# A change to a kernel

A Trainium2 kernel in Tile for eight cores. Each change is traced through the code before it is run; then its result is given, and at the end why.

## The inputs

From the reference program:

~~~python
D_MODEL = 1024
BATCH = 1
SEQ = 512
DEPTH = 1
SB_HEADS = 16
SB_HEAD_DIM = 64
SB_WIDTH = SB_HEADS * SB_HEAD_DIM
CONV_CHANNELS = D_MODEL
CONV_WIDTH = 31
D_FF = 2816
Q_BLOCK = 128
N_SUBLAYERS = 3
N_MOD = 3
MACARON_WEIGHT = 0.5
DEEPNORM_ALPHA = (2.0 * DEPTH) ** 0.25
DEEPNORM_BETA = (8.0 * DEPTH) ** -0.25
LN_EPS = 1e-5
IN_SPLITS = (SB_WIDTH, SB_WIDTH, SB_WIDTH, CONV_CHANNELS, CONV_CHANNELS, D_MODEL, D_MODEL)
IN_WIDTH = sum(IN_SPLITS)
kernel_name = "hybrid_stickbreak_conformer_macaron_deepnorm_adaln"
_first_inputs = setup_float32
~~~

The reference program's inputs, by name, type and shape, before any split over the cores:

~~~text
x: bfloat16 [1, 512, 1024]
c: bfloat16 [1, 1024]
w_ada: bfloat16 [1, 1024, 9216]
b_ada: bfloat16 [1, 9216]
ffn1_w_gu: bfloat16 [1, 1024, 5632]
ffn1_w_down: bfloat16 [1, 2816, 1024]
ln1_g: bfloat16 [1, 1024]
ln1_b: bfloat16 [1, 1024]
w_in: bfloat16 [1, 1024, 7168]
w_sb_out: bfloat16 [1, 1024, 1024]
conv_w: bfloat16 [1, 31, 1024]
conv_b: bfloat16 [1, 1024]
conv_ln_g: bfloat16 [1, 1024]
conv_ln_b: bfloat16 [1, 1024]
w_conv_out: bfloat16 [1, 1024, 1024]
w_out: bfloat16 [1, 1024, 1024]
ln2_g: bfloat16 [1, 1024]
ln2_b: bfloat16 [1, 1024]
ffn2_w_gu: bfloat16 [1, 1024, 5632]
ffn2_w_down: bfloat16 [1, 2816, 1024]
ln3_g: bfloat16 [1, 1024]
ln3_b: bfloat16 [1, 1024]
~~~

## The kernel

This version passes the check below.

~~~python
from concourse import mybir
import concourse.bass as bass
F32 = mybir.dt.float32
BF = mybir.dt.bfloat16
I32 = mybir.dt.int32
ACT = mybir.ActivationFunctionType
ALU = mybir.AluOpType
RG = [list(range(8))]
ALPHA = 2.0 ** 0.25
EPS = 1e-5
C = 256
NC = 2
COLS8 = ("core_a", "core_b", "hbm")
MMB = 4
ATB = 4
def input_shard_spec():
    return {
        "c": (None, COLS8),
        "w_ada": (None, COLS8, None),
        "ffn1_w_down": (None, COLS8, None),
        "ffn2_w_down": (None, COLS8, None),
        "conv_w": (None, None, COLS8),
        "conv_b": (None, COLS8),
    }
def kernel(tc, ins, outs):
    nc = tc.nc
    out = outs[0]
    with (
        tc.sbuf_pool(name="wts", bufs=1) as wp,
        tc.sbuf_pool(name="big", bufs=1) as bp,
        tc.sbuf_pool(name="tmp", bufs=2) as tp,
        tc.psum_pool(name="ps", bufs=4) as pp,
    ):
        G(nc, tc, ins, out, wp, bp, tp, pp).run()
def advance(g, n=1):
    for _ in range(n):
        next(g, None)
def drain(g):
    for _ in g:
        pass
def weave(main, *sides):
    for i, _ in enumerate(main):
        for at, g, n in sides:
            if at == i:
                advance(g, n)
def mix(*turns):
    left = [[g, n] for g, n in turns]
    while any(n for _, n in left):
        for t in left:
            if t[1]:
                advance(t[0])
                t[1] -= 1
class G:
    def __init__(self, nc, tc, ins, out, wp, bp, tp, pp):
        self.nc, self.tc, self.ins, self.out = nc, tc, ins, out
        self.wp, self.bp, self.tp, self.pp = wp, bp, tp, pp
        self.trig = {}
    def mm(self, shape, dt=F32):
        return self.pp.tile(shape, dt, name="mm", tag="mm", bufs=MMB)
    def att(self, shape, dt=F32):
        return self.pp.tile(shape, dt, name="att", tag="att", bufs=ATB)
    def bc(self, ap2, n):
        return ap2.unsqueeze(2).to_broadcast([ap2.shape[0], ap2.shape[1], n])
    def run(self):
        tc, bp = self.tc, self.bp
        recv = {}
        def rt(name, shape, dt=BF):
            recv[name] = bp.tile(shape, dt, name=name)
        rt("mA", [128, 8, 16], F32)
        rt("mB", [128, 8, 24], F32)
        rt("mC", [128, 8, 32], F32)
        for c in range(NC):
            rt(f"rs{c}", [128, 2, 8, 128])
            rt(f"u2{c}", [128, 8, 8, 32])
            rt(f"ca{c}", [128, 8, 32])
            rt(f"gt{c}", [128, 8, 64])
            rt(f"at{c}", [128, 8, 32])
        bufs = [t[:] for t in recv.values()]
        recv = {n: t[:].rearrange("p r b t -> p r (b t)") if n[0] == "u" else t[:] for n, t in recv.items()}
        for c in range(NC):
            rs, u = recv.pop(f"rs{c}"), recv[f"u2{c}"]
            recv[f"u3{c}"] = u
            for h in range(2):
                recv[f"rs1{c}{h}"] = recv[f"rs2{c}{h}"] = rs[:, h]
                recv[f"o{c}{h}"] = u[64 * h : 64 * h + 64]
        names = list(recv)
        with tc.collective(replica_groups=RG, shared_outs=bufs, sems=len(names)) as cc:
            self.cc = cc
            self.recv = recv
            self.sem = dict(zip(names, cc.sems))
            E = mybir.EngineType
            with tc.manual_schedule(engines={E.PE, E.Activation, E.DVE, E.Pool, E.SP}):
                self.body()
    def send(self, name, src, pattern, a2a):
        dst = self.recv[name]
        kw = {"rearrange": pattern} if a2a else {"repeat": pattern}
        inc = self.cc.remote_dma_broadcast_einops(dst, src, remote_sem=self.sem[name], **kw)
        self.trig[name] = self.cc.last_trigger
        self.cc.wait_inc(self.sem[name], inc, acquire=[dst])
    def preload(self, f):
        t = self.tp.tile([128, 1], F32, name="pl", tag="pl")
        self.nc.scalar.activation(t[:], self.onesm[:, 0:1], f)
    def warm(self, n):
        ps = self.mm([128, 128])
        for _ in range(n):
            self.nc.tensor.matmul(ps[:], lhsT=self.ident[:], rhs=self.ident[:], start=True, stop=True)
    def behind(self, load, name):
        t = self.trig[name]
        t = getattr(t, "ins", t)
        self.tc.add_manual_dep(
            load.ins, t.name, mybir.DependencyInfo(mybir.DependencyClass.Sync, mybir.DependencyReason.DATA), reason="gate"
        )
    def consts(self):
        nc, bp = self.nc, self.bp
        self.ident = bp.tile([128, 128], BF, name="ident")
        nc.gpsimd.memset(self.ident[:], 1.0)
        nc.gpsimd.affine_select(
            out=self.ident[:], in_=self.ident[:], pattern=[[-1, 128]], compare_op=ALU.is_equal,
            fill=0.0, base=0, channel_multiplier=1,
        )
        self.nones = bp.tile([128, 128], BF, name="nones")
        nc.gpsimd.memset(self.nones[:], -1.0)
        self.hbuf = bp.tile([128, 30 + 512], BF, name="hbuf")
        nc.gpsimd.memset(self.hbuf[:, 0:30], 0.0)
        self.onesm = bp.tile([128, 128], BF, name="onesm")
        nc.gpsimd.memset(self.onesm[:], 1.0 / 1024.0)
        self.ntri = bp.tile([128, 128], BF, name="ntri")
        nc.gpsimd.affine_select(
            out=self.ntri[:], in_=self.nones[:], pattern=[[-1, 128]], compare_op=ALU.is_ge,
            fill=0.0, base=0, channel_multiplier=1,
        )
        self.negm = bp.tile([128, 128], BF, name="negm")
        nc.gpsimd.memset(self.negm[:], -1e30)
        nc.gpsimd.affine_select(
            out=self.negm[:], in_=self.negm[:], pattern=[[-1, 128]], compare_op=ALU.is_ge,
            fill=0.0, base=0, channel_multiplier=1,
        )
    def loads_first(self):
        nc, wp, bp, ins = self.nc, self.wp, self.bp, self.ins
        self.wada = wp.tile([128, 72, 128], BF, name="wada", tag="early1")
        self.wf = self.wada[:].rearrange("p a b -> p (a b)")
        nc.sync.dma_start(out=self.wf[:, 0:2048], in_=ins["w_ada"][0][:, 0:2048])
        self.cT = bp.tile([128, 1], BF, name="cT")
        nc.scalar.dma_start(out=self.cT[:], in_=ins["c"].rearrange("o p -> p o"))
        self.xu = wp.tile([128, 8192], BF, name="xu", tag="early2")
        self.x = self.xu[:, 0:4096].rearrange("p (b d) -> p b d", b=4)
        self.u1 = self.xu[:, 4096:8192].rearrange("p (b d) -> p b d", b=8)
        self.xr = ins["x"][0].rearrange("(b p) d -> p b d", p=128)
        nc.sync.dma_start(out=self.x[:, 0:2, :], in_=self.xr[:, 0:2, :])
        self.va = bp.tile([72, 128], BF, name="va")
        nc.scalar.dma_start(out=self.va[:], in_=ins["b_ada"][0].rearrange("(i f) -> i f", i=72))
        self.pid = nc.sync.partition_id()
        self.wgu, self.wd = {}, {}
        self.load_gu(1, 0)
        self.vcw = bp.tile([32, 128], BF, name="vcw")
        self.vln = bp.tile([64, 128], BF, name="vln")
    LNV = ["ln1_g", "ln1_b", "ln2_g", "ln2_b", "conv_ln_g", "conv_ln_b", "ln3_g", "ln3_b"]
    def load_vecs(self, eng, a, b):
        for n in range(a, b):
            eng.dma_start(
                out=self.vln[8 * n : 8 * n + 8, :], in_=self.ins[self.LNV[n]][0].rearrange("(k p) -> k p", p=128)
            )
    def load_gu(self, n, j):
        nc, pid = self.nc, self.pid
        if j == 0:
            self.wgu[n] = self.wp.tile([128, 8, 2, 352], BF, name=f"wgu{n}", tag="wgu")
        src = self.ins[f"ffn{n}_w_gu"][0].rearrange("(k p) (j f) -> p k j f", p=128, j=2)
        return nc.sync.dma_start(out=self.wgu[n][:, :, j, :], in_=src[:, :, j, bass.ds(pid * 352, 352)])
    def load_d(self, n):
        nc = self.nc
        w = self.wd[n] = self.wp.tile([128, 3, 1024], BF, name=f"wd{n}", tag="wd")
        src = self.ins[f"ffn{n}_w_down"][0]
        r = nc.sync.dma_start(out=w[:, 0:2, :], in_=src[0:256, :].rearrange("(k p) d -> p k d", p=128))
        nc.sync.dma_start(out=w[0:96, 2, :], in_=src[256:352, :])
        return r
    def load_ada(self, a, b):
        return self.nc.sync.dma_start(out=self.wf[:, 128 * a : 128 * b], in_=self.ins["w_ada"][0][:, 128 * a : 128 * b])
    def load_win(self, cols):
        src = self.ins["w_in"][0].rearrange("(k p) (i f) -> p k i f", p=128, i=7)
        o = self.pid * 128
        return [
            self.nc.sync.dma_start(out=self.win[:, :, i, :], in_=src[:, :, i, bass.ds(o, 128)]) for i in cols
        ]
    def load_sq(self, name, tag, half):
        if half == 0:
            self.wo[name] = self.wp.tile([128, 8, 1024], BF, name=name, tag=tag)
        w = self.wo[name]
        src = self.ins[name][0].rearrange("(k p) f -> p k f", p=128)
        r = [
            self.nc.sync.dma_start(out=w[:, k : k + 2, :], in_=src[:, k : k + 2, :])
            for k in range(4 * half, 4 * half + 4, 2)
        ]
        return r[0]
    def mods_part(self, name, i0, n):
        nc, bp = self.nc, self.bp
        ps = self.mm([128, n])
        for i in range(n):
            nc.tensor.matmul(ps[:, i : i + 1], lhsT=self.wada[:, i0 + i, :], rhs=self.scT[:], start=True, stop=True)
        part = bp.tile([128, n], F32, name="part" + name)
        nc.vector.tensor_copy(part[:], ps[:])
        self.send(name, part[:], "R p i -> S p R i", False)
    def mods_sum(self, name, i0, n):
        nc, bp = self.nc, self.bp
        red = bp.tile([128, n], F32, name="red" + name)
        nc.vector.tensor_reduce(
            out=red[:], in_=self.recv[name].rearrange("p r i -> p i r"), op=ALU.add, axis=mybir.AxisListType.X
        )
        mod = bp.tile([128, n // 8, 8], F32, name="mod" + name)
        nc.vector.tensor_tensor(
            out=mod[:].rearrange("p i f -> p (i f)"), in0=red[:], in1=self.bada[:, i0 : i0 + n], op=ALU.add
        )
        return mod
    def t8(self, name):
        return self.bp.tile([128, 8], F32, name=name)
    def vec(self, n):
        return self.vln_t[:, 8 * n : 8 * n + 8]
    def fold(self, nm, n, sh, sc):
        nc, t8, vec = self.nc, self.t8, self.vec
        g, b, s = t8(f"G{nm}"), t8(f"B{nm}"), t8(f"s{nm}")
        nc.vector.tensor_scalar(out=s[:], in0=sc, scalar1=1.0, scalar2=None, op0=ALU.add)
        nc.vector.tensor_tensor(out=g[:], in0=vec(n), in1=s[:], op=ALU.mult)
        nc.vector.tensor_tensor(out=b[:], in0=vec(n + 1), in1=s[:], op=ALU.mult)
        nc.vector.tensor_tensor(out=b[:], in0=b[:], in1=sh, op=ALU.add)
        ag, ab = t8(f"ag{nm}"), t8(f"ab{nm}")
        nc.vector.tensor_scalar(out=ag[:], in0=vec(n), scalar1=ALPHA, scalar2=None, op0=ALU.mult)
        nc.vector.tensor_scalar(out=ab[:], in0=vec(n + 1), scalar1=ALPHA, scalar2=None, op0=ALU.mult)
        return g[:], b[:], ag[:], ab[:]
    def scaled(self, name, ap, f):
        t = self.t8(name)
        self.nc.vector.tensor_scalar(out=t[:], in0=ap, scalar1=f, scalar2=None, op0=ALU.mult)
        return t[:]
    def xstage(self, c, evac):
        nc = self.nc
        pss = []
        for f2 in range(4):
            ps = self.att([128, 2, C], BF)
            for i in range(2):
                fb = 2 * f2 + i
                for b in range(2):
                    nc.tensor.transpose(
                        ps[:, i, 128 * b : 128 * b + 128], self.x[:, 2 * c + b, 128 * fb : 128 * fb + 128], self.ident[:]
                    )
            pss.append(ps)
            if c == 0:
                yield
        for f2, ps in enumerate(pss):
            for i in range(2):
                fb = 2 * f2 + i
                o = self.u1[:, fb, C * c : C * c + C]
                if evac[fb] == "D":
                    nc.vector.tensor_scalar(
                        out=o, in0=ps[:, i], scalar1=self.sc1p[:, fb : fb + 1], scalar2=self.sh1[:, fb : fb + 1],
                        op0=ALU.mult, op1=ALU.add,
                    )
                else:
                    nc.scalar.activation(
                        o, ps[:, i], ACT.Identity, bias=self.sh1[:, fb : fb + 1], scale=self.sc1p[:, fb : fb + 1]
                    )
            if c == 1:
                yield
    def xown(self):
        nc, bp = self.nc, self.bp
        ps = self.mm([128, 8, 64], BF)
        for fb in range(8):
            nc.tensor.transpose(ps[:, fb, :], self.xo[:, 128 * fb : 128 * fb + 128], self.ident[0:64, 0:64])
        self.xoT = bp.tile([128, 8, 64], BF, name="xoT")
        nc.scalar.copy(self.xoT[:], ps[:])
    def ffn(self, n, c, rhs, gs, evac):
        nc = self.nc
        wgu, wd = self.wgu[n], self.wd[n]
        hT = self.tp.tile([128, 3, C], BF, name=f"hT{n}", tag="hT")
        sas = []
        for j in range(2):
            for m in range(3):
                M = 128 if m < 2 else 96
                p = self.mm([128, C])
                for k in range(8):
                    nc.tensor.matmul(
                        p[:M, :], lhsT=wgu[:, k, j, 128 * m : 128 * m + M], rhs=rhs(k), start=(k == 0), stop=(k == 7)
                    )
                if j == 0:
                    sa = self.tp.tile([128, C], F32, name="sa", tag="sa", bufs=4)
                    nc.scalar.activation(sa[:M, :], p[:M, :], ACT.Silu)
                    sas.append(sa)
                else:
                    nc.vector.tensor_tensor(out=hT[:M, m, :], in0=sas[m][:M, :], in1=p[:M, :], op=ALU.mult)
                yield
        snd = self.tp.tile([128, 2, 8, 4, 32], BF, name="snd", tag="snd")
        for fb in range(8):
            ps = self.mm([128, C])
            for k in range(3):
                K = 128 if k < 2 else 96
                nc.tensor.matmul(
                    ps[:], lhsT=wd[:K, k, 128 * fb : 128 * fb + 128], rhs=hT[:K, k, :], start=(k == 0), stop=(k == 2)
                )
            pv = ps[:].rearrange("p (s t) -> p s t", t=32)
            g = gs()
            if evac[fb] == "A":
                nc.scalar.activation(snd[:, fb // 4, :, fb % 4, :], pv, ACT.Copy, scale=g[:, fb : fb + 1])
            else:
                nc.vector.tensor_scalar(
                    out=snd[:, fb // 4, :, fb % 4, :], in0=pv, scalar1=g[:, fb : fb + 1], scalar2=None, op0=ALU.mult
                )
            if fb % 4 == 3:
                h = fb // 4
                self.send(f"rs{n}{c}{h}", snd[:, h].rearrange("p s b t -> p s (b t)"), "R p S f -> S p R f", True)
            yield
    def pre_norm(self, n, c, add):
        nc, tp = self.nc, self.tp
        ps = self.mm([128, 8, 32])
        pre = tp.tile([128, 8, 32], F32, name="pre", tag="pre")
        pb = tp.tile([128, 2, 8, 32], BF, name="pb", tag="pb")
        for h in range(2):
            fb = slice(4 * h, 4 * h + 4)
            r = self.recv[f"rs{n}{c}{h}"]
            for k in range(8):
                nc.tensor.matmul(
                    ps[:, fb, :].rearrange("p b t -> p (b t)"), lhsT=self.ident[:], rhs=r[:, k, :],
                    start=(k == 0), stop=(k == 7),
                )
            add(fb, ps[:, fb], pre[:, fb])
            nc.scalar.activation(pb[:, 1, fb], pre[:, fb], ACT.Square)
            nc.vector.tensor_copy(pb[:, 0, fb], pre[:, fb])
            yield
        return pre, pb
    def norm(self, pre, pb, g, b, odt, root=False, halves=False):
        nc, tp = self.nc, self.tp
        st = self.mm([128, 2, 32])
        if pre.dtype == BF:
            for i, src in ((0, pre), (1, pb[:, 1])):
                for fb in range(8):
                    nc.tensor.matmul(st[:, i, :], lhsT=self.onesm[:], rhs=src[:, fb, :], start=(fb == 0), stop=(fb == 7))
        else:
            for fb in range(8):
                nc.tensor.matmul(st[:], lhsT=self.onesm[:], rhs=pb[:, :, fb, :], start=(fb == 0), stop=(fb == 7))
        V = nc.vector
        def sm(name):
            return tp.tile([128, 32], F32, name=name, tag=name)
        s = tp.tile([128, 2, 32], F32, name="st", tag="st")
        V.tensor_copy(s[:], st[:])
        yield
        m2, v, y, t = sm("m2"), sm("v"), sm("y"), sm("t")
        V.tensor_tensor(out=m2[:], in0=s[:, 0, :], in1=s[:, 0, :], op=ALU.mult)
        yield
        d = tp.tile([128, 8, 32], F32, name="d", tag="d")
        V.scalar_tensor_tensor(out=v[:], in0=s[:, 1, :], scalar=EPS, in1=m2[:], op0=ALU.add, op1=ALU.subtract)
        yield
        if not root:
            V.tensor_tensor(out=d[:], in0=pre[:], in1=s[:, 0, :].unsqueeze(1).to_broadcast([128, 8, 32]), op=ALU.subtract)
            yield
        V.tensor_scalar(out=v[:], in0=v[:], scalar1=EPS, scalar2=None, op0=ALU.max)
        yield
        dg = tp.tile([128, 8, 32], F32, name="dg", tag="dg")
        if root:
            nc.gpsimd.tensor_tensor(
                out=d[:], in0=pre[:], in1=s[:, 0, :].unsqueeze(1).to_broadcast([128, 8, 32]), op=ALU.subtract
            )
            nc.gpsimd.tensor_tensor(out=dg[:], in0=d[:], in1=self.bc(g, 32), op=ALU.mult)
            nc.scalar.activation(t[:], v[:], ACT.Sqrt)
            V.reciprocal(out=y[:], in_=t[:])
            yield
        else:
            V.tensor_scalar(
                out=y[:].bitcast(I32), in0=v[:].bitcast(I32), scalar1=-0.5, scalar2=float(0x5F3759DF),
                op0=ALU.mult, op1=ALU.add,
            )
            yield
            V.tensor_tensor(out=dg[:], in0=d[:], in1=self.bc(g, 32), op=ALU.mult)
            yield
            for _ in range(2):
                V.tensor_tensor(out=t[:], in0=y[:], in1=y[:], op=ALU.mult)
                yield
                V.scalar_tensor_tensor(out=t[:], in0=t[:], scalar=-0.5, in1=v[:], op0=ALU.mult, op1=ALU.mult)
                yield
                V.scalar_tensor_tensor(out=y[:], in0=t[:], scalar=1.5, in1=y[:], op0=ALU.add, op1=ALU.mult)
                yield
        rb = y[:].unsqueeze(1).to_broadcast([128, 8, 32])
        o = tp.tile([128, 8, 32], odt, name="no", tag="no" + str(odt))
        for fb in (slice(0, 4), slice(4, 8)) if halves else (slice(0, 8),):
            n = fb.stop - fb.start
            V.tensor_tensor(out=dg[:, fb], in0=dg[:, fb], in1=y[:].unsqueeze(1).to_broadcast([128, n, 32]), op=ALU.mult)
            if not halves:
                yield
            V.tensor_tensor(out=o[:, fb], in0=dg[:, fb], in1=self.bc(b[:, fb], 32), op=ALU.add)
        return o, d, rb
    def ln_resid(self, c, pre, pb, tabs, uname, store):
        nc, tp = self.nc, self.tp
        g, b, ag, ab = tabs
        u, d, rb = yield from self.norm(pre, pb, g, b, BF)
        self.send(f"{uname}{c}", u[:].rearrange("p b t -> p (b t)"), "R p f -> S p R f", False)
        yield
        ax = tp.tile([128, 8, 32], F32, name="ax" + uname, tag="ax" + uname)
        nc.gpsimd.tensor_tensor(out=ax[:], in0=d[:], in1=rb, op=ALU.mult)
        nc.gpsimd.tensor_tensor(out=ax[:], in0=ax[:], in1=self.bc(ag, 32), op=ALU.mult)
        nc.gpsimd.tensor_tensor(out=ax[:], in0=ax[:], in1=self.bc(ab, 32), op=ALU.add)
        store[c] = ax
    def ln1(self, c):
        def add(fb, ps, out):
            self.nc.vector.scalar_tensor_tensor(
                out=out, in0=self.xoT[:, fb, 32 * c : 32 * c + 32], scalar=ALPHA, in1=ps, op0=ALU.mult, op1=ALU.add
            )
        pre, pb = yield from self.pre_norm(1, c, add)
        yield from self.ln_resid(c, pre, pb, self.t2, "u2", self.ax1)
        yield
    def win_step(self, c, which):
        nc = self.nc
        u = self.recv[f"u2{c}"].rearrange("p r (b t) -> p r b t", t=32)
        cols = slice(C * c, C * c + C)
        for w in which:
            if w == "t":
                pvt = self.mm([128, 2, 128], BF)
                for tb in range(2):
                    nc.tensor.transpose(pvt[:, tb, :], vT[:, 128 * tb : 128 * tb + 128], self.ident[:])
                nc.vector.tensor_copy(self.vt[:, 2 * c : 2 * c + 2, :], pvt[:])
                continue
            ps = self.mm([128, C])
            i = "qkvabGH".index(w)
            for k in range(8):
                nc.tensor.matmul(ps[:], lhsT=self.win[:, k, i, :], rhs=u[:, :, k, :], start=(k == 0), stop=(k == 7))
            if w == "b":
                th = self.tp.tile([128, C], F32, name="th", tag="th")
                nc.scalar.activation(th[:], ps[:], ACT.Tanh, scale=0.5)
            elif w == "a":
                nc.vector.scalar_tensor_tensor(
                    out=self.hbuf[:, 30 + C * c : 30 + C * c + C], in0=th[:], scalar=1.0, in1=ps[:],
                    op0=ALU.add, op1=ALU.mult,
                )
            elif w == "q":
                nc.vector.tensor_scalar(
                    out=self.qT[:, cols], in0=ps[:], scalar1=0.125, scalar2=None, op0=ALU.mult
                )
            elif w == "k":
                nc.vector.tensor_copy(self.kT[:, cols], ps[:])
            elif w == "v":
                vT = self.tp.tile([128, C], BF, name="vT", tag="vT")
                nc.vector.tensor_copy(vT[:], ps[:])
            else:
                j = "GH".index(w)
                if j == 0:
                    gs = self.tp.tile([128, 8, 2, 32], BF, name="gs", tag="gs")
                nc.scalar.activation(gs[:, :, j, :], ps[:].rearrange("p (s t) -> p s t", t=32), ACT.Tanh, scale=0.5)
                if j == 1:
                    self.send(f"gt{c}", gs[:].rearrange("p s j t -> p (s j t)"), "R p (S f) -> S p R f", True)
            yield
    def taps(self, c, js):
        acc = self.acc[c] = self.tp.tile([128, C], F32, name="acc", tag="acc")
        for n, j in enumerate(js):
            h = self.hbuf[:, C * c + j : C * c + j + C]
            w = self.cw[:, j : j + 1]
            if n == 0:
                self.nc.gpsimd.tensor_scalar(out=acc[:], in0=h, scalar1=w, scalar2=0.5, op0=ALU.mult, op1=ALU.mult)
            else:
                t = self.tp.tile([128, C], F32, name="tap", tag="tap")
                self.nc.gpsimd.tensor_scalar(out=t[:], in0=h, scalar1=w, scalar2=0.5, op0=ALU.mult, op1=ALU.mult)
                self.nc.gpsimd.tensor_tensor(out=acc[:], in0=acc[:], in1=t[:], op=ALU.add)
            yield
    def conv(self, c, js):
        nc = self.nc
        ps = self.mm([128, C])
        for j in js:
            nc.tensor.matmul(
                ps[:], lhsT=self.diag[:, j, :], rhs=self.hbuf[:, C * c + j : C * c + j + C],
                start=(j == js[0]), stop=(j == js[-1]),
            )
            if j != js[-1]:
                yield
        cs = self.tp.tile([128, C], BF, name="cs", tag="cs")
        nc.vector.scalar_tensor_tensor(
            out=cs[:], in0=ps[:], scalar=self.convb, in1=self.acc[c][:], op0=ALU.add, op1=ALU.add
        )
        self.send(f"ca{c}", cs[:], "R p (S t) -> S p R t", True)
        yield
    def conv_ln(self, c):
        nc, tp = self.nc, self.tp
        pre = self.recv[f"ca{c}"]
        pb = tp.tile([128, 2, 8, 32], BF, name="pb", tag="pb")
        nc.scalar.activation(pb[:, 1], pre, ACT.Square)
        yield
        h, _, _ = yield from self.norm(pre, pb, self.hcg, self.hcb, F32)
        yield
        th = tp.tile([128, 8, 32], F32, name="cth", tag="cth")
        nc.scalar.activation(th[:], h[:], ACT.Tanh)
        yield
        s = tp.tile([128, 8, 32], BF, name="cslu", tag="cslu")
        nc.vector.scalar_tensor_tensor(out=s[:], in0=th[:], scalar=1.0, in1=h[:], op0=ALU.add, op1=ALU.mult)
        self.cs[c] = s
        yield
    def attention(self, c):
        nc, tp = self.nc, self.tp
        nj = 2 * (c + 1)
        t0 = C * c
        lo = [max(0, 128 * j - t0) for j in range(nj)]
        pairs = [list(range(b, b + 2)) for b in range(0, nj, 2)]
        zs, sbs, ws = {}, {}, {}
        def act(out, ps, pr, f):
            if 128 * pr[1] < t0:
                nc.scalar.activation(out[:], ps[:], f)
                return
            for n, j in enumerate(pr):
                nc.scalar.activation(out[:, n, lo[j] :], ps[:, n, lo[j] :], f)
        for h in range(2):
            hp = slice(64 * h, 64 * h + 64)
            for pr in pairs:
                ps = self.att([128, 2, C])
                for n, j in enumerate(pr):
                    nc.tensor.matmul(
                        ps[:, n, lo[j] :], lhsT=self.kT[hp, 128 * j : 128 * j + 128], rhs=self.qT[hp, t0 + lo[j] : t0 + C],
                        start=(n == 0), stop=True, skip_group_check=True,
                    )
                    if 128 * j >= t0:
                        nc.tensor.matmul(
                            ps[:, n, lo[j] : lo[j] + 128], lhsT=self.ident[:], rhs=self.negm[:],
                            start=False, stop=True, skip_group_check=True,
                        )
                sb = tp.tile([128, 2, C], BF, name="sb", tag="sb", bufs=4)
                act(sb, ps, pr, ACT.Softplus)
                for n, j in enumerate(pr):
                    zs[h, j], sbs[h, j] = (ps, n), (sb, n)
            yield
        for h in range(2):
            for pr in pairs:
                for j in pr:
                    ps, n = zs[h, j]
                    for jj in range(j, nj):
                        sb, nn = sbs[h, jj]
                        nc.tensor.matmul(
                            ps[:, n, lo[jj] :], lhsT=(self.ntri if jj == j else self.nones)[:], rhs=sb[:, nn, lo[jj] :],
                            start=False, stop=True, skip_group_check=True,
                        )
                w = tp.tile([128, 2, C], BF, name="w", tag="w", bufs=4)
                act(w, ps, pr, ACT.Exp)
                for n, j in enumerate(pr):
                    ws[h, j] = (w, n)
            yield
        po = self.mm([128, C])
        for h in range(2):
            hp = slice(64 * h, 64 * h + 64)
            for j in range(nj):
                w, n = ws[h, j]
                nc.tensor.matmul(
                    po[hp, lo[j] :], lhsT=self.vt[:, j, 64 * h : 64 * h + 64], rhs=w[:, n, lo[j] :],
                    start=(j == 0), stop=(j == nj - 1), skip_group_check=True,
                )
        ao = tp.tile([128, C], BF, name="ao", tag="ao")
        nc.scalar.copy(ao[:], po[:])
        self.send(f"at{c}", ao[:], "R p (S t) -> S p R t", True)
        yield
    def proj(self, name, rhs):
        ps = self.mm([128, 8, 32])
        w = self.wo[name]
        for fb in range(8):
            for k in range(8):
                self.nc.tensor.matmul(
                    ps[:, fb, :], lhsT=w[:, k, 128 * fb : 128 * fb + 128], rhs=rhs[:, k, :], start=(k == 0), stop=(k == 7)
                )
        return ps
    def merge(self, c):
        nc, tp = self.nc, self.tp
        g = self.recv[f"gt{c}"]
        a = tp.tile([128, 8, 32], F32, name="ma", tag="ma")
        b = tp.tile([128, 8, 32], F32, name="mb", tag="mb")
        m = tp.tile([128, 8, 32], BF, name="mo", tag="mo")
        pc = self.proj("w_conv_out", self.cs[c])
        nc.vector.scalar_tensor_tensor(out=b[:], in0=g[:, :, 32:64], scalar=1.0, in1=pc[:], op0=ALU.add, op1=ALU.mult)
        yield
        py = self.proj("w_sb_out", self.recv[f"at{c}"])
        nc.vector.scalar_tensor_tensor(out=a[:], in0=g[:, :, 0:32], scalar=1.0, in1=py[:], op0=ALU.add, op1=ALU.mult)
        nc.vector.tensor_tensor(out=m[:], in0=a[:], in1=b[:], op=ALU.add)
        yield
        po = self.proj("w_out", m)
        pre = tp.tile([128, 8, 32], F32, name="pre", tag="pre")
        nc.vector.tensor_tensor(out=a[:], in0=po[:], in1=self.bc(self.hg2, 32), op=ALU.mult)
        nc.vector.tensor_tensor(out=pre[:], in0=a[:], in1=self.ax1[c][:], op=ALU.add)
        pb = tp.tile([128, 2, 8, 32], BF, name="pb", tag="pb")
        nc.scalar.activation(pb[:, 1], pre[:], ACT.Square)
        nc.vector.tensor_copy(pb[:, 0], pre[:])
        yield
        yield from self.ln_resid(c, pre, pb, self.t3, "u3", self.ax2)
        yield
    def final(self, c):
        nc, tp = self.nc, self.tp
        def add(fb, ps, out):
            nc.vector.tensor_tensor(out=out, in0=ps, in1=self.ax2[c][:, fb], op=ALU.add)
        if c == 1:
            self.preload(ACT.Sqrt)
        pre, pb = yield from self.pre_norm(2, c, add)
        o, _, _ = yield from self.norm(pre, pb, self.vec(6), self.vec(7), BF, root=c == 1, halves=c == 1)
        yield
        pt = self.mm([128, 2, 128], BF)
        os_ = tp.tile([128, C], BF, name="os", tag="os")
        dst = self.out[0, C * c : C * c + C, :].rearrange("(r t) (q f) -> q t r f", t=32, q=4)
        for e in range(2):
            ep = slice(64 * e, 64 * e + 64)
            for fb in range(4 * e, 4 * e + 4):
                q, h = fb // 2, fb % 2
                nc.tensor.transpose(pt[32 * q : 32 * q + 32, h, :], o[:, fb, :], self.ident[:], tile_position=(0, 32 * q))
            nc.vector.tensor_copy(os_[ep], pt[ep].rearrange("p h f -> p (h f)"))
            if e == 0 and c == 0:
                continue
            for k in range(e + 1 if c == 0 else 1):
                k = k if c == 0 else e
                self.send(f"o{c}{k}", os_[64 * k : 64 * k + 64], "R p f -> S p R f", False)
        yield
        for q in range(4):
            oa = self.recv[f"o{c}{q // 2}"]
            (nc.sync if q % 2 == 0 or c == 0 else nc.scalar).dma_start(
                out=dst[q], in_=oa[32 * (q % 2) : 32 * (q % 2) + 32]
            )
        yield
    def body(self):
        nc, bp, wp = self.nc, self.bp, self.wp
        self.consts()
        self.loads_first()
        self.qT = bp.tile([128, 512], BF, name="qT")
        self.kT = bp.tile([128, 512], BF, name="kT")
        self.vt = bp.tile([128, 4, 128], BF, name="vt")
        self.win = wp.tile([128, 8, 7, 128], BF, name="win")
        self.ax1, self.ax2, self.cs, self.wo, self.acc = {}, {}, {}, {}, {}
        self.scT = bp.tile([128, 1], BF, name="scT")
        nc.scalar.activation(self.scT[:], self.cT[:], ACT.Silu)
        self.warm(26)
        self.mods_part("mA", 0, 16)
        self.warm(6)
        self.behind(self.load_ada(16, 40), "mA")
        self.load_gu(1, 1)
        self.load_d(1)
        nc.sync.dma_start(out=self.x[:, 2:4, :], in_=self.xr[:, 2:4, :])
        self.xo = bp.tile([64, 1024], BF, name="xo")
        for c in range(2):
            nc.sync.dma_start(
                out=self.xo[32 * c : 32 * c + 32, :], in_=self.ins["x"][0, bass.ds(self.pid * 32 + C * c, 32), :]
            )
        nc.scalar.dma_start(out=self.vcw[0:31, :], in_=self.ins["conv_w"][0])
        nc.scalar.dma_start(out=self.vcw[31:32, :], in_=self.ins["conv_b"][:, :])
        self.load_vecs(nc.scalar, 0, 3)
        pv = self.mm([128, 72], BF)
        nc.tensor.transpose(pv[:], self.va[:], self.ident[0:72, 0:72])
        xa = self.xstage(0, "DADADADD")
        advance(xa, 4)
        self.warm(14)
        self.bada = bp.tile([128, 72], F32, name="bada")
        nc.vector.tensor_copy(self.bada[:], pv[:])
        mod = self.mods_sum("mA", 0, 16)
        self.sh1 = mod[:, 0, :]
        self.sc1p = self.t8("sc1p")
        nc.vector.tensor_scalar(out=self.sc1p[:], in0=mod[:, 1, :], scalar1=1.0, scalar2=None, op0=ALU.add)
        drain(xa)
        self.load_vecs(nc.scalar, 3, 8)
        self.diag = bp.tile([128, 31, 128], BF, name="diag")
        cw = bp.tile([128, 32], F32, name="cw")
        self.convb = cw[:, 31:32]
        self.cw = cw
        def diags(eng, a, b):
            for j in range(a, b):
                eng.tensor_scalar(
                    out=self.diag[:, j, :], in0=self.ident[:], scalar1=cw[:, j : j + 1], scalar2=0.5,
                    op0=ALU.mult, op1=ALU.mult,
                )
        def conv_weights():
            pv = self.mm([128, 32], BF)
            nc.tensor.transpose(pv[:], self.vcw[:], self.ident[0:32, 0:32])
            nc.vector.tensor_copy(cw[:], pv[:])
            diags(nc.vector, 20, 31)
            yield
        def mid_mods():
            self.mods_part("mB", 16, 24)
            self.behind(self.load_win((4, 3, 0))[0], "mB")
            diags(nc.gpsimd, 4, 16)
            yield
            pv = self.mm([128, 64], BF)
            nc.tensor.transpose(pv[:], self.vln[:], self.ident[0:64, 0:64])
            self.vln_t = bp.tile([128, 64], F32, name="vln_t")
            nc.vector.tensor_copy(self.vln_t[:], pv[:])
            mod = self.mods_sum("mB", 16, 24)
            self.hg1 = self.scaled("hg1", mod[:, 0, :], 0.5)
            yield
            self.t2 = self.fold("2", 0, mod[:, 1, :], mod[:, 2, :])
            self.hcg = self.scaled("hcg", self.vec(4), 0.5)
            self.hcb = self.scaled("hcb", self.vec(5), 0.5)
            yield
        mods = mid_mods()
        xb = self.xstage(1, "DADADADA")
        weave(
            self.ffn(1, 0, lambda k: self.u1[:, k, 0:C], lambda: self.hg1, "ADADADAD"),
            (1, conv_weights(), 1), (1, mods, 1), (5, mods, 1), *[(i, xb, 1) for i in (6, 7, 8, 9)],
        )
        diags(nc.gpsimd, 16, 20)
        ld = self.load_win((1, 2, 5, 6))
        self.behind(ld[0], "rs101")
        self.xown()
        advance(mods)
        l1a, l1b = self.ln1(0), self.ln1(1)
        weave(
            self.ffn(1, 1, lambda k: self.u1[:, k, C : 2 * C], lambda: self.hg1, "AAAAAAAA"),
            *[(i, l1a, n) for i, n in ((0, 1), (1, 1), (2, 6), (3, 6), (4, 3))],
        )
        drain(l1a)
        self.behind(self.load_ada(40, 72), "rs111")
        self.load_sq("w_conv_out", "early2", 0)
        def last_mods():
            self.mods_part("mC", 40, 32)
            yield
            mod = self.mods_sum("mC", 40, 32)
            self.hg2 = self.scaled("hg2", mod[:, 0, :], 0.5)
            self.hg3 = self.scaled("hg3", mod[:, 3, :], 0.5)
            self.t3 = self.fold("3", 2, mod[:, 1, :], mod[:, 2, :])
            yield
        mods = last_mods()
        at0, at1 = self.attention(0), self.attention(1)
        c0, c1 = self.conv_ln(0), self.conv_ln(1)
        PA, PB = 4, 7
        tp0, tp1 = self.taps(0, range(PA)), self.taps(1, range(PB))
        weave(
            self.win_step(0, "baqkvGtH"),
            (1, tp0, 3), *[(i, l1b, n) for i, n in ((0, 1), (1, 1), (2, 4), (3, 6), (4, 6))], (5, mods, 1), (6, at0, 2),
        )
        advance(tp0, 2)
        drain(l1b)
        self.behind(self.load_sq("w_conv_out", "early2", 1), "u21")
        cv = self.conv(0, range(PA, 31))
        advance(cv, 12)
        advance(mods, 1)
        drain(cv)
        self.behind(self.load_sq("w_sb_out", "early1", 0), "ca0")
        self.load_sq("w_sb_out", "early1", 1)
        advance(at0, 2)
        weave(
            self.win_step(1, "baGHqkvt"),
            (0, c0, 1), (1, c0, 4), (1, at0, 1), (1, tp1, PB), (2, c0, 6), (3, c0, 3), (4, c0, 3), (5, at1, 2), (6, c0, 1),
        )
        drain(c0)
        self.behind(self.load_sq("w_out", "wout", 0), "at0")
        self.load_sq("w_out", "wout", 1)
        drain(self.conv(1, range(PB, 31)))
        self.behind(self.load_gu(2, 0), "ca1")
        self.load_gu(2, 1)
        self.load_d(2)
        mg0, mg1 = self.merge(0), self.merge(1)
        advance(mg0)
        advance(c1)
        advance(mg0)
        advance(c1, 6)
        advance(at1)
        advance(c1, 10)
        advance(mg0)
        advance(at1)
        advance(c1)
        advance(mg0)
        advance(at1)
        advance(mg0, 1)
        self.preload(ACT.Silu)
        advance(mg0, 13)
        drain(c1)
        drain(mg0)
        advance(mg1, 3)
        f0, f1 = self.final(0), self.final(1)
        u = self.recv["u30"].rearrange("p r (b t) -> p r b t", t=32)
        weave(
            self.ffn(2, 0, lambda k: u[:, :, k, :], lambda: self.hg3, "AAAAADAD"),
            *[(i, mg1, n) for i, n in ((1, 6), (2, 6), (3, 1), (5, 4))],
        )
        drain(mg1)
        u_ = self.recv["u31"].rearrange("p r (b t) -> p r b t", t=32)
        weave(
            self.ffn(2, 1, lambda k: u_[:, :, k, :], lambda: self.hg3, "AAAAADAD"),
            *[(i, f0, n) for i, n in ((1, 1), (2, 1), (3, 5), (4, 5), (5, 5), (13, 1))],
        )
        advance(f1, 1)
        drain(f0)
        self.warm(8)
        advance(f1, 2)
        self.warm(34)
        drain(f1)
~~~

## The check

Each version is built for the chip and then run in the instruction-level simulator with its race detector on. The run must end, and the outputs must be finite and agree with the reference within bounds. A version can fail by a data race, a semaphore race, a deadlock, NaN or inf, wrong values, a read of memory that it has not written, or a refusal by the build. The simulator fills memory that was never written with NaN and refuses most reads of bytes that still belong to an earlier tile. Tile gives a tile its slot at its first write; tiles of one tag take their slots in the order in which the code first writes them, while other ready work may be reordered; a deadlock over slots is found when the kernel is built. The race detector takes semaphore waits and drains, with what follows from them, as order. Queue order serves between TensorE's matmuls and transposes, except in the row-tile case below; on another engine it does not order a compute instruction's write after an earlier compute instruction's read, whatever the distance. It also counts as data races, when nothing orders them, two engines on one PSUM bank and 32-partition quadrant, reads included; two matmuls from different row tiles of one tiling mode into one bank and quadrant; and two Pool instructions in which different Q7 cores both read or both write the same 16 partitions, the cores being counted from each operand's start partition. A wait on an engine's compute instruction covers its earlier compute instructions. Most reads of SBUF or PSUM bytes last written under another tensor's name are refused, padding included.

## Change 1, to the kernel above

~~~diff
--- before.py
+++ after.py
@@ -151,7 +151,7 @@
         nc.scalar.dma_start(out=self.va[:], in_=ins["b_ada"][0].rearrange("(i f) -> i f", i=72))
         self.pid = nc.sync.partition_id()
         self.wgu, self.wd = {}, {}
-        self.load_gu(1, 0)
+        self.load_gu(1, 0, slice(0, 4))
         self.vcw = bp.tile([32, 128], BF, name="vcw")
         self.vln = bp.tile([64, 128], BF, name="vln")
     LNV = ["ln1_g", "ln1_b", "ln2_g", "ln2_b", "conv_ln_g", "conv_ln_b", "ln3_g", "ln3_b"]
@@ -160,12 +160,14 @@
             eng.dma_start(
                 out=self.vln[8 * n : 8 * n + 8, :], in_=self.ins[self.LNV[n]][0].rearrange("(k p) -> k p", p=128)
             )
-    def load_gu(self, n, j):
+    def load_gu(self, n, j, ks=slice(0, 8)):
         nc, pid = self.nc, self.pid
-        if j == 0:
+        if n not in self.wgu:
             self.wgu[n] = self.wp.tile([128, 8, 2, 352], BF, name=f"wgu{n}", tag="wgu")
         src = self.ins[f"ffn{n}_w_gu"][0].rearrange("(k p) (j f) -> p k j f", p=128, j=2)
-        return nc.sync.dma_start(out=self.wgu[n][:, :, j, :], in_=src[:, :, j, bass.ds(pid * 352, 352)])
+        return nc.sync.dma_start(
+            out=self.wgu[n][:, ks, j, :], in_=src[:, ks, j, bass.ds(pid * 352, 352)]
+        )
     def load_d(self, n):
         nc = self.nc
         w = self.wd[n] = self.wp.tile([128, 3, 1024], BF, name=f"wd{n}", tag="wd")
@@ -554,19 +556,26 @@
                     ps[:, fb, :], lhsT=w[:, k, 128 * fb : 128 * fb + 128], rhs=rhs[:, k, :], start=(k == 0), stop=(k == 7)
                 )
         return ps
-    def merge(self, c):
+    def merge(self, c, order):
         nc, tp = self.nc, self.tp
         g = self.recv[f"gt{c}"]
         a = tp.tile([128, 8, 32], F32, name="ma", tag="ma")
         b = tp.tile([128, 8, 32], F32, name="mb", tag="mb")
         m = tp.tile([128, 8, 32], BF, name="mo", tag="mo")
-        pc = self.proj("w_conv_out", self.cs[c])
-        nc.vector.scalar_tensor_tensor(out=b[:], in0=g[:, :, 32:64], scalar=1.0, in1=pc[:], op0=ALU.add, op1=ALU.mult)
-        yield
-        py = self.proj("w_sb_out", self.recv[f"at{c}"])
-        nc.vector.scalar_tensor_tensor(out=a[:], in0=g[:, :, 0:32], scalar=1.0, in1=py[:], op0=ALU.add, op1=ALU.mult)
-        nc.vector.tensor_tensor(out=m[:], in0=a[:], in1=b[:], op=ALU.add)
-        yield
+        for w in order:
+            if w == "c":
+                pc = self.proj("w_conv_out", self.cs[c])
+                nc.vector.scalar_tensor_tensor(
+                    out=b[:], in0=g[:, :, 32:64], scalar=1.0, in1=pc[:], op0=ALU.add, op1=ALU.mult
+                )
+            else:
+                py = self.proj("w_sb_out", self.recv[f"at{c}"])
+                nc.vector.scalar_tensor_tensor(
+                    out=a[:], in0=g[:, :, 0:32], scalar=1.0, in1=py[:], op0=ALU.add, op1=ALU.mult
+                )
+            if w == order[1]:
+                nc.vector.tensor_tensor(out=m[:], in0=a[:], in1=b[:], op=ALU.add)
+            yield
         po = self.proj("w_out", m)
         pre = tp.tile([128, 8, 32], F32, name="pre", tag="pre")
         nc.vector.tensor_tensor(out=a[:], in0=po[:], in1=self.bc(self.hg2, 32), op=ALU.mult)
@@ -618,10 +627,11 @@
         self.ax1, self.ax2, self.cs, self.wo, self.acc = {}, {}, {}, {}, {}
         self.scT = bp.tile([128, 1], BF, name="scT")
         nc.scalar.activation(self.scT[:], self.cT[:], ACT.Silu)
-        self.warm(26)
+        self.warm(18)
         self.mods_part("mA", 0, 16)
         self.warm(6)
-        self.behind(self.load_ada(16, 40), "mA")
+        self.behind(self.load_gu(1, 0, slice(4, 8)), "mA")
+        self.load_ada(16, 40)
         self.load_gu(1, 1)
         self.load_d(1)
         nc.sync.dma_start(out=self.x[:, 2:4, :], in_=self.xr[:, 2:4, :])
@@ -637,7 +647,7 @@
         nc.tensor.transpose(pv[:], self.va[:], self.ident[0:72, 0:72])
         xa = self.xstage(0, "DADADADD")
         advance(xa, 4)
-        self.warm(14)
+        self.warm(6)
         self.bada = bp.tile([128, 72], F32, name="bada")
         nc.vector.tensor_copy(self.bada[:], pv[:])
         mod = self.mods_sum("mA", 0, 16)
@@ -665,7 +675,7 @@
         def mid_mods():
             self.mods_part("mB", 16, 24)
             self.behind(self.load_win((4, 3, 0))[0], "mB")
-            diags(nc.gpsimd, 4, 16)
+            diags(nc.gpsimd, 3, 16)
             yield
             pv = self.mm([128, 64], BF)
             nc.tensor.transpose(pv[:], self.vln[:], self.ident[0:64, 0:64])
@@ -692,7 +702,7 @@
         l1a, l1b = self.ln1(0), self.ln1(1)
         weave(
             self.ffn(1, 1, lambda k: self.u1[:, k, C : 2 * C], lambda: self.hg1, "AAAAAAAA"),
-            *[(i, l1a, n) for i, n in ((0, 1), (1, 1), (2, 6), (3, 6), (4, 3))],
+            *[(i, l1a, n) for i, n in ((0, 1), (1, 1), (2, 5), (3, 4), (4, 4))],
         )
         drain(l1a)
         self.behind(self.load_ada(40, 72), "rs111")
@@ -708,13 +718,13 @@
         mods = last_mods()
         at0, at1 = self.attention(0), self.attention(1)
         c0, c1 = self.conv_ln(0), self.conv_ln(1)
-        PA, PB = 4, 7
+        PA, PB = 5, 3
         tp0, tp1 = self.taps(0, range(PA)), self.taps(1, range(PB))
         weave(
             self.win_step(0, "baqkvGtH"),
             (1, tp0, 3), *[(i, l1b, n) for i, n in ((0, 1), (1, 1), (2, 4), (3, 6), (4, 6))], (5, mods, 1), (6, at0, 2),
         )
-        advance(tp0, 2)
+        drain(tp0)
         drain(l1b)
         self.behind(self.load_sq("w_conv_out", "early2", 1), "u21")
         cv = self.conv(0, range(PA, 31))
@@ -723,47 +733,60 @@
         drain(cv)
         self.behind(self.load_sq("w_sb_out", "early1", 0), "ca0")
         self.load_sq("w_sb_out", "early1", 1)
+        mg0, mg1 = self.merge(0, "sc"), self.merge(1, "cs")
         advance(at0, 2)
-        weave(
-            self.win_step(1, "baGHqkvt"),
-            (0, c0, 1), (1, c0, 4), (1, at0, 1), (1, tp1, PB), (2, c0, 6), (3, c0, 3), (4, c0, 3), (5, at1, 2), (6, c0, 1),
-        )
+        wb = self.win_step(1, "baGHqkvt")
+        advance(wb, 1)
+        advance(c0, 1)
+        advance(wb, 1)
+        drain(tp1)
+        advance(c0, 5)
+        advance(at0)
+        cv = self.conv(1, range(PB, 31))
+        advance(cv, 10)
+        advance(c0, 11)
+        drain(cv)
+        self.behind(self.load_sq("w_out", "wout", 0), "ca1")
+        self.load_sq("w_out", "wout", 1)
         drain(c0)
-        self.behind(self.load_sq("w_out", "wout", 0), "at0")
-        self.load_sq("w_out", "wout", 1)
-        drain(self.conv(1, range(PB, 31)))
+        advance(wb, 2)
+        advance(c1)
+        advance(wb, 1)
+        advance(c1, 3)
+        advance(wb, 1)
+        advance(at1, 2)
+        advance(c1, 12)
+        advance(mg0)
+        advance(mg0)
+        advance(wb, 1)
+        advance(mg0)
+        advance(wb, 1)
         self.behind(self.load_gu(2, 0), "ca1")
         self.load_gu(2, 1)
         self.load_d(2)
-        mg0, mg1 = self.merge(0), self.merge(1)
-        advance(mg0)
-        advance(c1)
-        advance(mg0)
-        advance(c1, 6)
-        advance(at1)
-        advance(c1, 10)
-        advance(mg0)
         advance(at1)
         advance(c1)
-        advance(mg0)
+        advance(mg0, 1)
+        advance(c1)
         advance(at1)
-        advance(mg0, 1)
+        advance(mg0, 6)
+        advance(mg1)
+        advance(at1)
         self.preload(ACT.Silu)
-        advance(mg0, 13)
+        advance(mg0, 7)
         drain(c1)
         drain(mg0)
-        advance(mg1, 3)
         f0, f1 = self.final(0), self.final(1)
         u = self.recv["u30"].rearrange("p r (b t) -> p r b t", t=32)
         weave(
             self.ffn(2, 0, lambda k: u[:, :, k, :], lambda: self.hg3, "AAAAADAD"),
-            *[(i, mg1, n) for i, n in ((1, 6), (2, 6), (3, 1), (5, 4))],
+            *[(i, mg1, n) for i, n in ((0, 1), (1, 1), (2, 6), (3, 3), (4, 3), (5, 4))],
         )
         drain(mg1)
         u_ = self.recv["u31"].rearrange("p r (b t) -> p r b t", t=32)
         weave(
             self.ffn(2, 1, lambda k: u_[:, :, k, :], lambda: self.hg3, "AAAAADAD"),
-            *[(i, f0, n) for i, n in ((1, 1), (2, 1), (3, 5), (4, 5), (5, 5), (13, 1))],
+            *[(i, f0, n) for i, n in ((1, 1), (2, 1), (3, 4), (4, 4), (5, 7), (13, 1))],
         )
         advance(f1, 1)
         drain(f0)
~~~

### Trace

1. The diff in order.
 - `load_gu` gains `ks` and tests `n not in self.wgu`. `loads_first` loads k 0..3 of `wgu1`.
 - `merge` takes `order` ("sc" or "cs"); tags ma, mb, mo and mm.
 - `warm` goes 26 to 18 and 14 to 6. `load_gu(1, 0, slice(4, 8))` is gated on mA, and `load_ada(16, 40)` follows it ungated.
 - Pool diags start at 3. The l1a turns become 1,1,5,4,4.
 - PA, PB go from 4,7 to 5,3. `drain(tp0)` replaces `advance(tp0, 2)`.
 - The second `win_step` is unrolled by hand with c0, c1, at0, at1, conv(1), mg0 and mg1. The w_out gate moves from at0 to ca1.
 - The mg1 and f0 turns change.

2. Are all bytes of `wgu1` written before the read? j=0 gets k 0..3, then k 4..7; j=1 gets all 8. Both sides of each half load are [128, 4, 352]. The first call makes the tile and the later ones find the key 1. For n=2, `load_gu(2, 0)` makes it and `load_gu(2, 1)` reuses it. `self.trig["mA"]` is set in `mods_part("mA")`, before the gate. The ungated `load_ada(16, 40)` writes wada columns disjoint from those mA reads, and mB reads it later. Every byte of the weight has a writer.

3. Does each conv tap get exactly one contribution? Chunk 0: taps 0..4 on Pool, conv 5..30. Chunk 1: taps 0..2, conv 3..30. The smallest diag index needed is 3; Pool writes 3..15, Pool 16..19, DVE 20..30. `cw` is written by `conv_weights()`, listed before `mods` at i=1, while `diags(nc.gpsimd, 3, 16)` runs in that mods turn. tp0 takes 3 turns, then is drained, which runs the remaining two taps before `cv` reads `acc[0]`. No tap is lost or doubled.

4. Does tp1 read hbuf before it is written? `advance(wb, 1)` runs "b", the next runs "a", which writes columns 286..541. Then `drain(tp1)` reads from 256 to 256+2+255 = 513. conv(1) reads up to 541, after the same write. Closed by the order of those lines and Tile's dependencies.

5. Turns of wb: "baGHqkvt" yields seven times, since "t" does `continue`. The eight advances are 1,1,2,1,1,1,1: b, a, G+H, q, k, v, then t in the last. `advance(at1, 2)` follows q and k, so qT and kT of chunk 1 are written. `vt` blocks 2 and 3 are written by t, before the fifth at1 turn makes `po`. No read precedes its writer.

6. Turns of conv_ln: Square is 1; `norm` without root yields copy, m2, v, d, max, y, dg, six Newton steps and the product, 14 in all, turns 2..15; the sum is 16, Tanh 17, `self.cs[c] = s` 18. c0 takes 1+5+11 = 17, then drain, before mg0. c1 takes 1+3+12 = 16, then two single turns: 18. `advance(mg1)` stands after the second, so `self.cs[1]` exists. c1 starts after `drain(cv)` sent ca1. A missing key is ruled out.

7. Turns of merge. mg0 "sc": "s" reads at0, sent by the fifth at0 turn (2+2+1). "c" reads `cs[0]`, and as `order[1]` it adds a and b, both written. mg1 "cs": "c" writes b; "s" comes at i=0 of ffn(2,0), after at1's fifth turn (2+1+1+1) sent at1; it is `order[1]` and adds. The third turn reads m and w_out. w_out is gated on "ca1", whose trigger is set by `drain(cv)` just above. mg0 takes 3+1+6+7 = 17 turns and its drain sends u30, before ffn(2,0) reads it. mg1 takes 1+18 = 19, its send being the 18th. Data flow holds.

8. l1a: two pre_norm turns, 14 norm turns, send on the 17th. The old plan gave 17; the new gives 15, so u20 is now sent in `drain(l1a)`, after rs111. Does anything read u20 earlier? `win_step(0)` starts after the drain. All cores run the same order, so no core waits on a send another places differently. Only time is lost.

9. Slots. Can a first write wait for a reader later on its own chain? mm has 4: conv(1) holds one across `advance(c0, 11)`, but c0 made its `st` at turn 2, so nothing else is claimed meanwhile. Merge frees each proj tile before its yield. att has 4: at0's two tiles are read by Exp in `advance(at0, 2)`, before at1 writes four; none is claimed until at1 ends. sb and w have 4: at0's two each are read by its own turns before at1 needs a third. pb, d, dg, y, st have 2: c0 is drained before c1 starts; mg0's norm starts with c1's norm at its end; mg1's norm starts after `drain(mg0)`. ma, mb, mo serve two merges with two slots. acc and cslu likewise. No cycle appears.

10. Remote writes into shared buffers. u30 lands where u20 was: a core's u30 send depends on b, hence on gt0 from every core, and each core sends gt0 after H, its last matmul on u20. u31 lands where u21 was: its send depends on at1 from every core, and each core's "v" matmul precedes the `po` matmuls that `nc.scalar.copy(ao[:], po[:])` waits for; the Trainium skill states that matmuls complete in program order. rs20 and rs21 replace rs10 and rs11, read in ln1 long before u30 or u31 left. o0: f0 takes 17 turns before i=13, then one, as the old total of 17 plus one; its send depends on rs20 from all cores, sent after each core's reads of u30. The removed weave carried no extra wait that these chains needed.

11. Engines and banks. New Pool work is the same `tensor_scalar` and `tensor_tensor` on SBUF, all from partition 0, so each Q7 core keeps its own partitions; no Pool operand is in PSUM. Attention turns now sit beside proj matmuls in other mm banks. No operand is new in kind, and no tile grew.

12. Weighing: no certain fault was met. The riskiest new access is the earlier and reordered second half, chiefly the u31 write over u21; it is closed by `py = self.proj("w_sb_out", self.recv[f"at{c}"])`, which waits for every core's at1. Next is `self.cs[1]`, set on the 18th c1 turn just before `advance(mg1)`. The forecast is a pass, with small doubt left for the builder's remote sends.

Verdict before the run: it passes the check (chance of passing: 85 in 100).

### Result

The version passed the check.

## Why change 1 passed

A near version read memory that it had not written, or went out of bounds:

~~~text
concourse.bass_interp.WorkerFailure: Worker process crashed during simulation: 1 (exit code 1), 3 (exit code 1), 4 (exit code 1), 5 (exit code 1), 6 (exit code 1), 7 (exit code 1), 8 (exit code 1)
Worker 1 raised RuntimeError: Attempt to read data for sbuf tensor diag_270 (id: 44) accessed memory that's uninitialized
(The other workers' errors are in this exception's `raised`, and on stderr.)
~~~

From that version to this one:

~~~diff
--- before.py
+++ after.py
@@ -676,5 +676,5 @@
             self.mods_part("mB", 16, 24)
             self.behind(self.load_win((4, 3, 0))[0], "mB")
-            diags(nc.gpsimd, 4, 16)
+            diags(nc.gpsimd, 3, 16)
             yield
             pv = self.mm([128, 64], BF)
~~~

The place most easily broken is the set of conv weights. `PB` falls from 7 to 3, so `drain(tp1)`, the Pool taps of chunk 1, covers taps 0, 1 and 2, and `cv = self.conv(1, range(PB, 31))` takes taps 3 to 30 as matmuls with `lhsT=self.diag[:, j, :]`. Tap 3 was a Pool tap of both chunks before (`PA, PB = 4, 7`), so no line wrote `diag[:, 3, :]`.

`diags(nc.gpsimd, 3, 16)` now writes it. With `diags(nc.gpsimd, 16, 20)` and `diags(nc.vector, 20, 31)`, blocks 3 to 30 are all filled, which is exactly the range read. Chunk 0 begins at `PA` = 5 and needs less.

The near version differs only in `diags(nc.gpsimd, 4, 16)`. Its conv(1) then reads block 3, which nothing wrote, and the message names `diag_270` as uninitialized. The message does not print the block, but that line is the only difference and it adds the writer of block 3 alone, so block 3 is the one that was read unwritten. The deciding rule is the check's: a plain matmul's read of unwritten memory, like this one of `diag`, is refused; the code supplies the ranges.

The trace in hindsight. The forecast was right. Step 3 decided it: it recounted the smallest block as 3 and the writers as 3..15, 16..19 and 20..30. Step 5's "eight advances" are seven calls that make eight turns; nothing rests on the word. Step 9 holds: attention(0) has `nj` = 2, so one pair per head and two att tiles, and merge and final take their PSUM tiles from mm; conv(1) keeps its mm tile only across c0's turns 7 to 17, while c0 claims its PSUM tile `st` in turn 2, within `advance(c0, 5)`. Step 12 named the u31 write as riskiest, though the near version failed at diag. The pass settles the slot and remote-send doubts for the check; no run on a chip is shown.

To carry over. When a change moves the split between taps done on Pool and taps done as matmuls, compare the lowest index of each chunk's matmul range with the union of the ranges that write the diagonal blocks.
